# A change to a kernel

A Trainium2 kernel in raw Bass. Each change is traced through the code before it is run; then its result is given, and at the end why.

## The inputs

From the reference program:

~~~python
D_MODEL = 1024
BATCH = 1
SEQ = 256
DEPTH = 2
N_META = 16
Q_BLOCK = 128
ROPE_THETA = 500000.0
RMS_EPS = 1e-6
MLA_HEADS = 8
MLA_NOPE = 64
MLA_ROPE = 32
MLA_V = 64
MLA_Q_RANK = 384
MLA_KV_RANK = 256
DIFF_HEADS = 4
DIFF_DH = 64
DIFF_ROPE = DIFF_DH // 4
D_FF = -(-(8 * D_MODEL) // (3 * 256)) * 256
COL_Q_LAT = MLA_Q_RANK
COL_KV_LAT = MLA_KV_RANK
COL_K_ROPE = MLA_ROPE
COL_DIFF_Q = DIFF_HEADS * 2 * DIFF_DH
COL_DIFF_K = DIFF_HEADS * 2 * DIFF_DH
COL_DIFF_V = DIFF_HEADS * 2 * DIFF_DH
COL_GATE_A = D_MODEL
COL_GATE_B = D_MODEL
IN_COLS = COL_Q_LAT + COL_KV_LAT + COL_K_ROPE + COL_DIFF_Q + COL_DIFF_K + COL_DIFF_V + COL_GATE_A + COL_GATE_B
kernel_name = "hybrid_mla_diffattn_gated_block"
_drawn_inputs = setup_inputs
def setup_inputs(seed: int = 0) -> dict:
    key = jax.random.key(seed)
    ks = jax.random.split(key, 20)
    f32 = jnp.float32
    def w(k, shape, fan_in):
        return jax.random.normal(k, shape, f32) * (fan_in ** -0.5)
    def gain(k, shape):
        return 1.0 + 0.02 * jax.random.normal(k, shape, f32)
    return {
        "x": jax.random.normal(ks[0], (BATCH, SEQ, D_MODEL), f32),
        "meta_tokens": jax.random.normal(ks[1], (N_META, D_MODEL), f32),
        "norm_mix_pre": gain(ks[2], (DEPTH, D_MODEL)),
        "norm_mix_post": gain(ks[3], (DEPTH, D_MODEL)),
        "norm_ffn_pre": gain(ks[4], (DEPTH, D_MODEL)),
        "norm_ffn_post": gain(ks[5], (DEPTH, D_MODEL)),
        "w_in": w(ks[6], (DEPTH, D_MODEL, IN_COLS), D_MODEL),
        "mla_q_norm": gain(ks[7], (DEPTH, MLA_Q_RANK)),
        "mla_kv_norm": gain(ks[8], (DEPTH, MLA_KV_RANK)),
        "mla_w_uq": w(ks[9], (DEPTH, MLA_Q_RANK, MLA_HEADS * (MLA_NOPE + MLA_ROPE)), MLA_Q_RANK),
        "mla_w_ukv": w(ks[10], (DEPTH, MLA_KV_RANK, MLA_HEADS * (MLA_NOPE + MLA_V)), MLA_KV_RANK),
        "w_o_mla": w(ks[11], (DEPTH, MLA_HEADS * MLA_V, D_MODEL), MLA_HEADS * MLA_V),
        "diff_lambda": 0.1 * jax.random.normal(ks[12], (DEPTH, 4, DIFF_DH), f32),
        "diff_subln": gain(ks[13], (DEPTH, 2 * DIFF_DH)),
        "w_o_diff": w(ks[14], (DEPTH, DIFF_HEADS * 2 * DIFF_DH, D_MODEL), DIFF_HEADS * 2 * DIFF_DH),
        "w_out": w(ks[15], (DEPTH, D_MODEL, D_MODEL), D_MODEL),
        "w_gate_up": w(ks[16], (DEPTH, D_MODEL, 2 * D_FF), D_MODEL),
        "w_down": w(ks[17], (DEPTH, D_FF, D_MODEL), D_FF),
    }
def setup_inputs(seed=0):
    import zlib
    import numpy as np
    out = dict(_drawn_inputs(seed))
    spreads = {}
    factors = {'norm_ffn_post': 3.379,
     'mla_q_norm': 8.0,
     'mla_kv_norm': 7.302,
     'diff_lambda': 8.0,
     'diff_subln': 7.788}
    for name, (base, spread) in spreads.items():
        noise = np.random.default_rng([zlib.crc32(name.encode()), seed]).standard_normal(out[name].shape)
        drawn = base * np.exp(spread * noise) if base else spread * noise
        out[name] = __import__('jax').numpy.asarray(drawn.astype(out[name].dtype))
    for name, factor in factors.items():
        out[name] = (out[name] * factor).astype(out[name].dtype)
    return out
~~~

## The kernel

This version passes the check below. Parts that the changes do not touch are left out, as marked.

~~~python
import concourse.bass as bass
from concourse import mybir
from contextlib import ExitStack
import math
import numpy as np
P = 128
D_MODEL, SEQ, DEPTH, N_META = 1024, 256, 2, 16
TOK = SEQ + N_META
MLA_HEADS, NOPE, ROPE, MLA_V = 8, 64, 32, 64
Q_RANK, KV_RANK = 384, 256
DIFF_HEADS, DIFF_DH = 4, 64
DIFF_ROPE = DIFF_DH // 4
D_FF = -(-(8 * D_MODEL) // (3 * 256)) * 256
THETA, EPS = 500000.0, 1e-6
MLA_SCALE = 1.0 / math.sqrt(NOPE + ROPE)
DIFF_SCALE = 1.0 / math.sqrt(DIFF_DH)
LAM_INIT = [0.8 - 0.6 * math.exp(-0.3 * l) for l in range(DEPTH)]
MASKED = -1e30
KC = D_MODEL // P
QC, KVC = Q_RANK // P, KV_RANK // P
FC = D_FF // P
HW = NOPE + ROPE
DOWN_SPLIT = (6, 6, 5, 5)
HALF = D_MODEL // 2
TAIL = 8
SLOT = 8 * P
RING, RAW, AHEAD, BANKS = 8, 4, 6, 4
# ... lines 28 to 49 left out
        "down": [0, 0, 0, 1] * KC}
TURNS = [("uq", 0), ("dv", 0), ("uq", 1), ("dv", 1), ("uq", 2), ("dv", 2), ("ukv", 0), ("dv", 3), ("ukv", 1)]
O_DQ = Q_RANK + KV_RANK + ROPE
O_DK = O_DQ + DIFF_HEADS * 2 * DIFF_DH
O_DV = O_DK + DIFF_HEADS * 2 * DIFF_DH
O_G = O_DV + DIFF_HEADS * 2 * DIFF_DH
G_MIXPRE, G_MIXPOST, G_FFNPRE, G_FFNPOST, G_Q, G_KV, G_SUB = 0, 8, 16, 24, 32, 35, 37
# ... lines 57 to 62 stand in the diff
def ends_of(l, name):
    return [1] * (FC - TAIL) + [0] * TAIL if name == "down" and l == DEPTH - 1 else ENDS[name]
class Plan:
    def __init__(self):
        self.slot, self.tile, self.name_of = {}, {}, []
        self.slot_done, self.tile_done = [], []
        done = 0
# ... lines 70 to 84 left out
        for t, (l, name) in enumerate(self.name_of):
# ... lines 86 to 88 left out
        self.bank, self.before = [], []
        last = {}
        for t, (l, name) in enumerate(self.name_of):
# ... lines 92 to 103 left out
        for l in range(DEPTH):
            for k in range(NORMS):
                if k in CHUNKS and (l or k != PRE_MIX):
                    K = l * NORMS + k
                    self.sq0[K], self.add0[K] = s, a
                    for c in range(1, CHUNKS[k]):
# ... lines 110 to 113 left out
                        users.append(("sum", K) if last else ("add", a))
                    s += CHUNKS[k]
def build_trunk(nc: bass.Bass, xT, x_rows, first_weights, weights, lam_in, consts, gain_rows, out):
# ... lines 117 to 120 left out
    with ctx:
# ... lines 122 to 129 left out
        (w_raw, w_hi, w_lo, x_sb, hh, hl, y, rstd_h, rstd_q, acc, sq, rc_d, rs_d, rc_q, rs_q,
         cst, identb, maskb, small, lat, tres), at = place(base, [
            ("w_raw", [P, RAW, SLOT], f32), ("w_hi", [P, RING, SLOT], f32r), ("w_lo", [P, RING, SLOT], f32r),
            ("x_sb", [P, GAIN_COLS + KC * TOK], f32), ("h_hi", [P, KC, TOK], f32r), ("h_lo", [P, KC, TOK], f32r),
# ... lines 134 to 138 left out
            ("small", [P, 104], f32), ("lat", [P, 2, TOK], f32),
            ("tres", [P, TOK], f32)])
        lat_tmp_at = at - 4 * 3 * TOK
        r = x_sb[:, GAIN_COLS:].rearrange("p (k t) -> p k t", k=KC)
        gain = x_sb[:, 0:DEPTH * GAINS].rearrange("p (l g) -> p l g", l=DEPTH)
# ... lines 144 to 149 left out
        k_t = nc.alloc_sbuf_tensor_at("k_t", [P, MLA_HEADS, TOK], f32, offset=base + 4 * ((RAW + 2 * RING) * SLOT + GAIN_COLS + 3 * KC * TOK))
# ... lines 151 to 166 left out
        (x_tok, x_sq), _ = place(att0 + 4 * 16 * TOK, [("x_tok", [P, 3, D_MODEL], f32), ("x_sq", [P, 3, D_MODEL], f32)])
# ... lines 168 to 172 left out
        (gain_bc, r_tok), _ = place(_, [("gain_bc", [P, D_MODEL], f32), ("r_tok", [P, 2, D_MODEL], f32)])
        assert _ <= nc.sbuf_usable_end
        (o_tok, o_sq), _ = place(base + 4 * ((RAW + 2 * RING) * SLOT + GAIN_COLS + KC * TOK), [("o_tok", [P, 2, D_MODEL], f32), ("o_sq", [P, 2, D_MODEL], f32)])
        assert _ <= base + 4 * ((RAW + 2 * RING) * SLOT + GAIN_COLS + 3 * KC * TOK)
# ... lines 177 to 180 left out
        eps = small[:, 0:1]
        ones = small[:, 1:2]
        neglam = small[:, 2:4]
        lam_e = small[:, 4:8]
        std = [small[:, 8 + 12 * i:20 + 12 * i] for i in range(2)]
        rec = [small[:, 32 + 12 * i:44 + 12 * i] for i in range(2)]
        mx = [small[:, 56 + 4 * i:60 + 4 * i] for i in range(2)]
        sm = [small[:, 64 + 4 * i:68 + 4 * i] for i in range(2)]
        mxm = small[0:16, 72:88]
        lamp = small[:, 92:96]
        idle = small[:, 90:91]
# ... lines 192 to 200 stand in the diff
            return ctx.enter_context(nc.semaphore(name))
        piece_in = [sem(f"piece_in{q}") for q in range(len(PIECES))]
# ... lines 203 to 209 stand in the diff
        dve_step = sem("dve_step")
        warm_ready, const_ready, lam_ready, lam_exp = sem("warm_ready"), sem("const_ready"), sem("lam_ready"), sem("lam_exp")
        sq_ready, sq_added = sem("sq_ready"), sem("sq_added")
        norm_sum, norm_std, norm_rec, norm_bc, norm_ready = (sem(n) for n in ("norm_sum", "norm_std", "norm_rec", "norm_bc", "norm_ready"))
        r_ready, h_hi, h_lo = sem("r_ready"), sem("h_hi_ready"), sem("h_lo_ready")
        lat_ready_hi, lat_ready_lo = sem("lat_hi_ready"), sem("lat_lo_ready")
        rope_in, rope_done, kr_ready = sem("rope_in"), sem("rope_done"), sem("kr_ready")
        k_copied, q_placed = sem("k_copied"), sem("q_placed")
        v_ready, v_copied = sem("v_ready"), sem("v_copied")
        v_padded, probs_padded = sem("v_padded"), sem("probs_padded")
        meta_half, meta_scores, meta_shift, meta_exp = (sem(n) for n in ("meta_half", "meta_scores", "meta_shift", "meta_exp"))
        meta_probs, meta_pt, meta_copied = sem("meta_probs"), sem("meta_pt"), sem("meta_copied")
        probs_first = sem("probs_first")
        scores_ready, negmax_ready, exp_ready, probs_ready = (sem(n) for n in ("scores_ready", "negmax_ready", "exp_ready", "probs_ready"))
        pt_ready, pt_copied, pv_ready, out_hi, out_copied = (sem(n) for n in ("pt_ready", "pt_copied", "pv_ready", "out_hi", "out_copied"))
        od_squared, od_ready, od_hi_ready, od_lo_ready = sem("od_squared"), sem("od_ready"), sem("od_hi_ready"), sem("od_lo_ready")
        sig_ready, mix_ready, mix_hi, mix_lo = sem("sig_ready"), sem("mix_ready"), sem("mix_hi"), sem("mix_lo")
        gain_rows_in, r_turned, r_tok_ready = sem("gain_rows_in"), sem("r_turned"), sem("r_tok_ready")
        o_done, o_summed, o_biased, o_rooted, o_scaled, o_inverse, o_ready = (
            sem(n) for n in ("o_done", "o_summed", "o_biased", "o_rooted", "o_scaled", "o_inverse", "o_ready"))
        silu_done, ff_prod, ff_hi_ready, ff_lo_ready = sem("silu_done"), sem("ff_prod"), sem("ff_hi_ready"), sem("ff_lo_ready")
# ... lines 231 to 235 left out
        def emptied(engine, t, more=0):
# ... lines 237 to 242 left out
        @block.sync
        def _(sp):
            def load(n, width, i=None, per=0):
                m = n if i is None else n + per * i
                if n >= FIRST + RAW:
                    sp.wait_ge(lo_ready, m - RAW + 1)
# ... lines 249 to 257 stand in the diff
            load(5, SLOT)
            load(6, SLOT)
            sp.dma_start(cst[:, 0:P], consts[:, 0:P]).then_inc(id_in, 16)
            sp.dma_start(x_tok[:, 0:2, :], x_rows[:, 0:2 * D_MODEL].rearrange("p (c d) -> p c d", c=2)).then_inc(rows_in, 16)
            sp.dma_start(x_tok[0:N_META, 2, :], x_rows[0:N_META, 2 * D_MODEL:]).then_inc(rows_in, 16)
            sp.dma_start(cst[:, P:], consts[:, 512:C_ALL]).then_inc(tables_in, 16)
            load(7, SLOT)
            sp.dma_start(stage, consts[:, P:512 + P].rearrange("p (a b) -> p a b", a=2)[:, :, 0:256]).then_inc(mask_in, 16)
            sp.dma_start(lam_raw, lam_in).then_inc(lam_loaded, 16)
            first = FIRST + RAW
            for l in range(DEPTH):
# ... lines 269 to 271 left out
                with sp.Fori(0, whole) as i:
# ... lines 273 to 276 left out
                if l < DEPTH - 1:
                    with sp.Fori(0, KC // 2) as i:
# ... lines 279 to 281 left out
            sp.wait_ge(pe_done, plan.tile_done[plan.tile[DEPTH - 1, "out", KC - 1]])
            sp.dma_start(gain_bc[:, :], gain_rows).then_inc(gain_rows_in, 16)
            for c in range(2):
                for n in range(2):
                    cols = slice(n * HALF, (n + 1) * HALF)
                    sp.wait_ge(o_ready, 2 * c + n + 1)
                    sp.dma_start(out[c * P:(c + 1) * P, cols], o_tok[:, c, cols]).then_inc(out_done, 16)
            sp.wait_ge(out_done, 16 * 4)
        @block.scalar
        def _(act):
            def split(n, i=None, per=0):
# ... lines 293 to 298 left out
                act.activation(w_hi[:, n % RING, :], w_raw[:, n % RAW, :], ACT.Copy).then_inc(hi_ready, 1)
            def square(K, c, src, t0):
                if c == 0:
                    if K >= 3:
                        act.wait_ge(norm_sum, K - 2)
                    dst = acc[:, K % 2, t0:]
                else:
                    if plan.sq_free[K, c]:
                        how, value = plan.sq_free[K, c]
                        act.wait_ge(sq_added if how == "add" else norm_sum, value)
                    dst = sq[:, plan.sq_place[K, c], t0:]
                act.activation(dst, src, ACT.Square).then_inc(sq_ready, 1)
            def root(K, bank, width, t0, heads=1, col=0):
# ... lines 312 to 315 left out
                act.activation(std[K % 2][:, 0:n], ps[bank][:, col:col + n], ACT.Sqrt, bias=eps, scale=1.0 / width).then_inc(norm_std, 1)
            def boundary(b, K, g, l):
                t0 = boundary_from(b)
                for c in range(KC):
                    act.wait_ge(r_ready, KC * (b - 1) + c + 1)
                    act.activation(hh[:, c, t0:], r[:, c, t0:], ACT.Copy, scale=gain[:, l, g + c:g + c + 1]).then_inc(h_hi, 1)
                    square(K, c, r[:, c, t0:], t0)
            act.wait_ge(const_ready, 1)
# ... lines 324 to 330 stand in the diff
                a, b = PIECES[i]
                ins = act.activation(w_hi[:, 0:FIRST, a * P:b * P], piece_of(w_first, a, b), ACT.Copy)
                if b == KC:
# ... lines 334 to 344 stand in the diff
            first_hi(6, 7)
            piece_split(5)
            split(FIRST)
            split(FIRST + 1)
            split(FIRST + 2)
            act.wait_ge(rows_in, 32)
            for c, (a, b) in enumerate(KEYS):
                n = b - a
                act.activation(x_sq[0:n, c, :], x_tok[0:n, c, :], ACT.Square, accum_out=x_sum[0:n, c:c + 1]).then_inc(row_squared, 1)
            act.wait_ge(row_squared, len(KEYS))
            act.activation(std[0][:, 0:len(KEYS)], x_sum, ACT.Sqrt, bias=eps, scale=1.0 / D_MODEL).then_inc(norm_std, 1)
            for l in range(DEPTH):
                t0, K0 = T0(l), NORMS * l
                S = lambda name, i=0: plan.slot[l, name, i]
                TL = lambda name, i=0: plan.tile[l, name, i]
                if l:
                    root(K0 + PRE_MIX, 7, D_MODEL, 0)
                for i in range(6):
                    split(S("lat") + i + HI_AHEAD)
                    if i == 5:
                        continue
# ... lines 366 to 369 left out
                    act.activation(lat_hi[:, i, c0:], lat[:, i % 2, c0:], ACT.Copy,
                                   scale=gain[:, l, G_Q + i:G_Q + i + 1]).then_inc(lat_ready_hi, 1)
# ... lines 372 to 395 left out
                def v_evac(g):
# ... lines 397 to 399 left out
                    for c, (a, b) in enumerate(KEYS):
# ... lines 401 to 405 left out
                def exps(u):
                    maps = [(4, 0, 0), (5, 1, 2)] if u < DIFF_HEADS else [(4 + u % 2, u % 2, 0)]
                    for m, (bank, e, s) in enumerate(maps):
                        act.wait_ge(negmax_ready, MAPS * l + first_map(u) + m + 1)
                        for part, (a, b) in enumerate(((B0, B1), (A0, A1))):
                            scale = DIFF_SCALE if u < DIFF_HEADS else pscale[:, part:part + 1]
                            last = act.activation(e_t[:, e, a:b], ps[bank][:, a:b], ACT.Exp, bias=mx[u % 2][:, s + part:s + part + 1],
                                                  scale=scale, accum_out=sm[u % 2][:, s + part:s + part + 1])
# ... lines 414 to 425 left out
                for i in range(16):
                    u = i - 4
                    if u < 0:
# ... lines 429 to 438 left out
                        elif l == 0:
                            act.wait_ge(meta_shift, 1)
                            act.activation(pm[:, 1, 0:128], pm[:, 0, 0:128], ACT.Exp, scale=pscale[0:16, 2:3])
                            act.activation(pm[:, 1, 128:256], pm[:, 0, 128:256], ACT.Exp, scale=DIFF_SCALE).then_inc(meta_exp, 1)
                        continue
# ... lines 444 to 451 left out
                    if u == UNITS - 1:
                        act.activation(idle_act, eps, ACT.Sqrt)
                    pt_evac(u)
                    if u == 5:
                        act.wait_ge(out_copied, UNITS * l + 4)
                        act.activation(b_t[:, :, t0:], od[:, :, t0:], ACT.Square).then_inc(od_squared, 1)
# ... lines 458 to 464 left out
                for i in range(2, 4):
                    split(S("oa") + i + HI_AHEAD)
                    for d in range(2 * i - 4, 2 * i - 2):
                        act.wait_ge(od_ready, DIFF_HEADS * l + d + 1)
                        act.activation(od_hi[:, d, t0:], od[:, d, t0:], ACT.Copy, scale=gsub[:, l:l + 1]).then_inc(od_hi_ready, 1)
                def square_tile(K, t, m):
                    if m == KC - 2:
                        act.activation(idle_act, eps, ACT.Sqrt)
# ... lines 473 to 488 left out
                root(K0 + POST_MIX, 7, D_MODEL, t0)
                boundary(2 * l + 1, K0 + PRE_FFN, G_FFNPRE, l)
                root(K0 + PRE_FFN, 7, D_MODEL, t0)
# ... lines 492 to 505 left out
                def hi_ff(j, i=None):
                    p = 0 if i is None else 4 * i
                    act.wait_ge(ff_prod, FC * l + j + 1 + p)
                    dst = ff_hi[:, j, t0:] if i is None else ff_hi[:, bass.ds(4 * i + j, 1), t0:]
                    src = pbuf[:, j % 2, t0:] if i is None else pbuf[:, j % 2:j % 2 + 1, t0:]
                    act.activation(dst, src, ACT.Copy).then_inc(ff_hi_ready, 1)
# ... lines 512 to 518 left out
                if l < DEPTH - 1:
# ... lines 520 to 523 left out
                    root(K0 + POST_FFN, 7, D_MODEL, t0)
                    boundary(2 * l + 2, K0 + NORMS + PRE_MIX, G_MIXPRE, l + 1)
            split(SD + HI_AHEAD)
            act.wait_ge(r_turned, 1)
            for q in range(4):
                c, n = q // 2, q % 2
                act.activation(r_tok[:, c, n * HALF:(n + 1) * HALF], ps[4 + q][:, :], ACT.Copy).then_inc(r_tok_ready, 1)
                split(SD + 1 + q + HI_AHEAD)
# ... lines 532 to 545 stand in the diff
                for c in range(1, CHUNKS[K % NORMS] - (K in PE_ADDS)):
                    pool.wait_ge(sq_ready, plan.sq0[K] + c + 1)
                    if c > 1:
                        pool.wait_ge(sq_added, plan.add0[K] + c - 1)
                    pool.tensor_tensor(acc[:, K % 2, t0:], acc[:, K % 2, t0:], sq[:, plan.sq_place[K, c], t0:], ALU.add).then_inc(sq_added, 1)
            def rope_add(l, i, dst, src):
                if i == 0:
# ... lines 553 to 556 left out
                pool.tensor_tensor(dst, dst, src, ALU.add).then_inc(rope_done, 1)
# ... lines 558 to 564 left out
            for l in range(DEPTH):
# ... lines 566 to 580 left out
                for m in range(KC):
                    emptied(pool, plan.tile[l, "ob", m])
                    pool.tensor_tensor(gates[:, 8 + m, t0:], gates[:, 8 + m, t0:], gates[:, m, t0:], ALU.add).then_inc(mix_ready, 1)
                sum_squares(K0 + POST_MIX, t0)
                sum_squares(K0 + PRE_FFN, t0)
                def product(j, i=None):
# ... lines 587 to 593 left out
                    pool.tensor_tensor(pbuf[:, j % 2, t0:], sbuf_[:, j % 2, t0:], ubuf[:, j % 2, t0:], ALU.mult).then_inc(ff_prod, 1)
# ... lines 595 to 603 left out
        def _(dve):
# ... lines 605 to 611 left out
            def split(n, i=None, per=0):
# ... lines 613 to 616 left out
                dve.tensor_tensor(w_lo[:, n % RING, :], w_raw[:, n % RAW, :], w_hi[:, n % RING, :].bitcast(f32),
# ... lines 618 to 624 left out
            def take(K, bank, dst, t0):
                dve.wait_ge(norm_bc, K + 1)
                dve.tensor_copy(dst[:, t0:], ps[bank][:, 64 + t0:64 + TOK]).then_inc(norm_ready, 1)
            def evac(t, dst, factor, rows=slice(0, P), t0=0):
                dve.wait_ge(pe_done, plan.tile_done[t])
                dve.tensor_tensor(dst, ps[bank_of(t)][rows, t0:TOK], factor, ALU.mult).then_inc(tile_free, 1)
            def lo_part(b, c, g, l, t0):
                dve.wait_ge(h_hi, KC * b + c + 1)
                dve.scalar_tensor_tensor(out=hl[:, c, t0:], in0=r[:, c, t0:], scalar=gain[:, l, g + c:g + c + 1],
                                         in1=hh[:, c, t0:].bitcast(f32), op0=ALU.mult, op1=ALU.subtract).then_inc(h_lo, 1)
            def residual(b, K, gp, lp, t0):
                parts, made = (tres, rstd_q), {}
                def product(c):
                    if c >= 2:
                        dve.wait_ge(r_ready, KC * (b - 1) + c - 1)
                    ins = dve.scalar_tensor_tensor(out=parts[c % 2][:, t0:], in0=y[:, c, t0:], scalar=gain[:, lp, gp + c:gp + c + 1],
                                                   in1=ps[7][:, 64 + t0:64 + TOK], op0=ALU.mult, op1=ALU.mult)
# ... lines 642 to 645 left out
                def add(c):
# ... lines 647 to 650 left out
                    dve.tensor_tensor(r[:, c, t0:], r[:, c, t0:], parts[c % 2][:, t0:], ALU.add).then_inc(r_ready, 1)
                product(0)
                add(0)
                product(1)
                add(1)
                for c in range(2, KC):
                    product(c)
                    lo_part(b, c - 2, *nxt(b), t0)
                    add(c)
# ... lines 660 to 664 left out
            dve.memset(eps, EPS).then_inc(const_ready, 1)
            dve.memset(ones, 1.0)
            dve.memset(identb[:, :], 0.0).then_inc(warm_ready, 1)
            def piece_split(i):
                a, b = PIECES[i]
                if b == KC:
                    dve.wait_ge(hi_ready, FIRST)
                else:
                    dve.wait_ge(piece_hi, i + 1)
                ins = dve.tensor_tensor(w_lo[:, 0:FIRST, a * P:b * P], piece_of(w_first, a, b), w_hi[:, 0:FIRST, a * P:b * P].bitcast(f32), ALU.subtract)
                if b == KC:
                    ins.then_inc(lo_ready, FIRST)
# ... lines 677 to 683 stand in the diff
            split(FIRST)
            split(FIRST + 1)
            split(FIRST + 2)
            recip(PRE_MIX, 0)
            take(PRE_MIX, 7, rstd_h, 0)
            def lambda_sums():
# ... lines 690 to 693 left out
                after(step(dve.tensor_tensor(prod, pairs[:, :, 0, :], pairs[:, :, 1, :], ALU.mult)))
                dve.reduce_sum(lamp, prod, AX.X).then_inc(lam_ready, 1)
            def lambdas():
                dve.wait_ge(lam_exp, 1)
                for l in range(DEPTH):
# ... lines 699 to 701 left out
                    step(dve.tensor_scalar(gsub[:, l:l + 1], gain[:, l, G_SUB:G_SUB + 1], 1.0 - LAM_INIT[l], None, ALU.mult))
                after(steps[0])
                dve.memset(idle, 0.0).then_inc(const_ready, 1)
            for l in range(DEPTH):
                t0, K0 = T0(l), NORMS * l
                S = lambda name, i=0: plan.slot[l, name, i]
                TL = lambda name, i=0: plan.tile[l, name, i]
# ... lines 709 to 713 left out
                def rotary_factors():
                    for dst, tab in ((rc_d, cos_d), (rs_d, sin_d)):
                        step(dve.tensor_tensor(dst[:, :], rstd_h[:, :], tab, ALU.mult))
                    for dst, tab in ((rc_q, cos_m), (rs_q, sin_m)):
                        v = step(dve.tensor_tensor(dst[64:96, :], rstd_h[64:96, :], tab[64:96, :], ALU.mult))
                    after(v)
                for i in range(5):
# ... lines 721 to 729 left out
                    dve.scalar_tensor_tensor(out=lat_lo[:, i, c0:], in0=lat[:, i % 2, c0:], scalar=gain[:, l, G_Q + i:G_Q + i + 1],
                                             in1=lat_hi[:, i, c0:].bitcast(f32), op0=ALU.mult, op1=ALU.subtract).then_inc(lat_ready_lo, 1)
# ... lines 732 to 739 left out
                v = step(dve.tensor_tensor(b_t[64:96, 0, :], ps[bank_of(t)][64:96, 0:TOK], rs_q[64:96, :], ALU.mult))
                evac(t, krope[64:96, :], rc_q[64:96, :], rows=slice(64, 96))
# ... lines 742 to 744 left out
                def query_scales(K, n):
                    dve.wait_ge(norm_rec, K + 1)
                    col = rec[K % 2]
                    step(dve.tensor_scalar(pscale[:, 0:1], col[:, n - 1:n], MLA_SCALE, None, ALU.mult))
                    v = step(dve.tensor_scalar(pscale[:, 1:2], col[:, n - 2:n - 1], MLA_SCALE, None, ALU.mult))
                    if n == 3:
                        dve.tensor_scalar(pscale[:, 2:3], col[:, 0:1], MLA_SCALE, None, ALU.mult)
                    after(v)
                    dve.tensor_scalar(nscale, pscale[:, 0:2], -1.0, None, ALU.mult).then_inc(norm_ready, 1)
                for st, base_c in (("dq", 0), ("dk", 4)):
# ... lines 755 to 758 left out
                    for i in range(4):
# ... lines 760 to 762 left out
                        v = step(dve.tensor_tensor(b[:, i, c0:], ps[bank_of(t)][:, c0:TOK], rs_d[:, c0:], ALU.mult))
# ... lines 764 to 775 left out
                for st, i in TURNS:
# ... lines 777 to 789 left out
                    elif i == 0:
                        for j in range(2):
                            t = TL("uq", j)
                            dve.wait_ge(pe_done, plan.tile_done[t])
                            products = step(dve.tensor_tensor(rot["uq"][:, j, t0:], ps[bank_of(t)][:, t0:TOK], sin_m[:, t0:], ALU.mult))
# ... lines 795 to 799 left out
                def negmax(u):
# ... lines 801 to 803 left out
                    for m, (bank, e, s) in enumerate(unit_maps(u)):
# ... lines 805 to 808 left out
                        if u < DIFF_HEADS:
                            dve.tensor_scalar(mx[u % 2][:, s:s + 2], mx[u % 2][:, s:s + 2], -DIFF_SCALE, None, ALU.mult).then_inc(negmax_ready, 1)
                        else:
                            dve.tensor_tensor(mx[u % 2][:, s:s + 2], mx[u % 2][:, s:s + 2], nscale, ALU.mult).then_inc(negmax_ready, 1)
                def probs(u):
# ... lines 814 to 819 left out
                    step(dve.tensor_scalar(e_t[:, e, B0:B1], e_t[:, e, B0:B1], s[:, 0:1], None, ALU.mult))
# ... lines 821 to 830 left out
                    for part, (a, b), done in ((1, (A0, A1), probs_first), (0, (B0, B1), probs_ready)):
                        dve.scalar_tensor_tensor(out=e_t[:, 0, a:b], in0=e_t[:, 1, a:b], scalar=s[:, 2 + part:3 + part],
                                                 in1=e_t[:, 0, a:b], op0=ALU.mult, op1=ALU.add).then_inc(done, 1)
# ... lines 834 to 843 left out
                for i in range(16):
                    u = i - 4
                    if u < 0:
# ... lines 847 to 851 left out
                        if i == 3 and l == 0:
# ... lines 853 to 863 left out
                            v = step(dve.tensor_scalar(mxm[:, 12:16], mxm[:, 12:16], neglam[0:16, 0:1], None, ALU.mult))
                            after(v)
                            v = step(dve.tensor_tensor(m3(pm[:, 2, :]), m3(pm[:, 1, :]), mxm[:, :, None].to_broadcast([16, 16, 16]), ALU.mult))
                            after(v)
                            dve.tensor_tensor(pm[:, 2, 128:192], pm[:, 2, 128:192], pm[:, 2, 192:256], ALU.add).then_inc(meta_probs, 1)
# ... lines 869 to 871 left out
                        continue
# ... lines 873 to 882 left out
                for m in range(KC):
# ... lines 884 to 886 left out
                    if m == 2:
                        dve.wait_ge(norm_bc, K + 1)
                        for d in range(DIFF_HEADS):
                            dve.tensor_tensor(od[:, d, t0:], ps[4 + d][:, 64 + t0:64 + TOK], od[:, d, t0:], ALU.mult).then_inc(od_ready, 1)
                    if m in (4, 5):
                        for d in (2 * m - 8, 2 * m - 7):
                            dve.wait_ge(od_hi_ready, DIFF_HEADS * l + d + 1)
                            dve.scalar_tensor_tensor(out=od_lo[:, d, t0:], in0=od[:, d, t0:], scalar=gsub[:, l:l + 1],
                                                     in1=od_hi[:, d, t0:].bitcast(f32), op0=ALU.mult, op1=ALU.subtract).then_inc(od_lo_ready, 1)
# ... lines 896 to 927 left out
                def pair(j, i=None, first=False):
# ... lines 929 to 934 left out
                    for k, buf in ((0, gbuf), (1, ubuf)):
# ... lines 936 to 938 left out
                        dve.tensor_tensor(buf[:, j % 2, t0:], ps[bank_of(t + k + (0 if i is None else RING))][:, t0:TOK], rstd_h[:, t0:], ALU.mult).then_inc(tile_free, 1)
# ... lines 940 to 943 left out
                def lo_ff(j, i=None):
                    p = 0 if i is None else 4 * i
                    dve.wait_ge(ff_hi_ready, FC * l + j + 1 + p)
                    at_j = slice(j, j + 1) if i is None else bass.ds(4 * i + j, 1)
# ... lines 948 to 962 left out
                    recip(K0 + POST_FFN, t0)
                    dve.wait_ge(norm_bc, K0 + POST_FFN + 1)
                    residual(2 * l + 2, K0 + POST_FFN, G_FFNPOST, l, t0)
            for k in range(FC):
                split(S("down") + k + AHEAD)
            dve.wait_ge(gain_rows_in, 16)
# ... lines 969 to 983 stand in the diff
        @block.tensor
        def _(pe):
            def slot_ready(n, i=None):
                pe.wait_ge(lo_ready, n + 1 + (0 if i is None else RING * i))
            def bank_free(t, i=None, per=0):
                if i is not None:
# ... lines 990 to 992 left out
            def block(t, n, at, width, hi, lo, t0, first, last, ahead=0):
                dst = ps[bank_of(t + ahead)][0:width, t0:TOK]
                wh, wl = (w[:, n % RING, at:at + width] for w in (w_hi, w_lo))
                pe.matmul(dst, wh, hi, start=first, stop=False)
                pe.matmul(dst, wh, lo, start=False, stop=False)
                return pe.matmul(dst, wl, hi, start=False, stop=last)
            def tile(t, n, at, width, src, t0, i=None, per=0, inside=None):
                bank_free(t, i, per)
                for k, (a, b) in enumerate(src):
                    if inside and k in inside:
                        inside[k]()
                    mm = block(t, n, at + k * width, width, a, b, t0, k == 0, k == len(src) - 1, ahead=0 if i is None else per)
                mm.then_inc(pe_done, 1)
            def first_tiles(tiles, ready):
# ... lines 1007 to 1010 left out
                def low(k):
                    pe.wait_ge(lo_sem, base + k + 1)
                    for t, n, src, t0 in tiles:
                        mm = pe.matmul(ps[bank_of(t)][:, t0:TOK], w_hi[:, n % RING, k * P:(k + 1) * P], src[k][1],
                                       start=False, stop=k == KC - 1)
                        if k == KC - 1:
                            mm.then_inc(pe_done, 1)
                for k in range(KC):
                    pe.wait_ge(hi_sem, base + k + 1)
                    for t, n, src, t0 in tiles:
                        for q, w in enumerate((w_hi, w_lo)):
# ... lines 1022 to 1026 left out
            def start_tiles(src):
                for i, (a, b) in enumerate(PIECES):
                    for k in range(a, b):
# ... lines 1030 to 1034 left out
                        for t in range(FIRST):
                            pe.matmul(ps[t][:, :TOK], w_hi[:, t, k * P:(k + 1) * P], src[k][0], start=k == 0, stop=False)
                    for k in range(a, b):
                        pe.wait_ge(h_lo, k + 1)
                        for t in range(FIRST):
                            pe.matmul(ps[t][:, :TOK], w_hi[:, t, k * P:(k + 1) * P], src[k][1], start=False, stop=False)
# ... lines 1041 to 1044 left out
                    for k in range(a, b):
                        for t in range(FIRST):
                            mm = pe.matmul(ps[t][:, :TOK], w_lo[:, t, k * P:(k + 1) * P], src[k][0], start=False, stop=k == KC - 1)
                            if k == KC - 1:
                                mm.then_inc(pe_done, 1)
            def first_spread():
                pe.wait_ge(id_in, 16)
                pe.wait_ge(norm_rec, 1)
                for c, (a, _) in enumerate(KEYS):
                    mm = pe.transpose(ps[7][:, 64 + a:64 + a + P], rec[0][:, c:c + 1].to_broadcast([P, P]), ident)
                mm.then_inc(norm_bc, 1)
            def sums(a, bank, col, srcs, count=True, last_ready=None):
                chunks = token_chunks(a)
                for s, src in enumerate(srcs):
                    if s:
                        last_ready()
                    for c, (t_a, _) in enumerate(chunks):
                        last = s == len(srcs) - 1 and c == len(chunks) - 1
                        mm = pe.matmul(ps[bank][:, col + c:col + c + 1], src[:, t_a:t_a + P], ones, start=s == 0 and c == 0, stop=last)
                if count:
                    mm.then_inc(norm_sum, 1)
# ... lines 1066 to 1073 left out
            def spread(K, bank, t0, col=0, count=True):
                for c, (a, _) in enumerate(token_chunks(t0)):
                    mm = pe.transpose(ps[bank][:, 64 + a:64 + a + P], rec[K % 2][:, col + c:col + c + 1].to_broadcast([P, P]), ident)
                if count:
                    mm.then_inc(norm_bc, int(count))
# ... lines 1079 to 1091 left out
            for l in range(DEPTH):
                t0, K0 = T0(l), NORMS * l
                S = lambda name, i=0: plan.slot[l, name, i]
                TL = lambda name, i=0: plan.tile[l, name, i]
# ... lines 1096 to 1130 left out
                def v_transposes(g):
# ... lines 1132 to 1139 left out
                    for c, (a, b) in enumerate(KEYS):
                        for s in range(4):
                            if g == 0:
                                mm = pe.transpose(ps[4 + c][0:b - a, s * P:(s + 1) * P], dv_t[:, s, a:b], ident)
                            else:
                                mm = pe.transpose(ps[4 + c][0:b - a, s * MLA_V:(s + 1) * MLA_V], kv_t[NOPE:, 4 * (g - 1) + s, a:b], ident[NOPE:, NOPE:])
                    mm.then_inc(v_ready, 1)
# ... lines 1147 to 1156 left out
                def meta_rows():
# ... lines 1158 to 1160 left out
                    for m, (q, k) in enumerate(maps):
                        mm = pe.matmul(ps[7][0:16, 16 * m:16 * m + 16], q, k[:, 0:16], start=False, stop=m == 15)
                        if m == 11:
                            mm.then_inc(meta_half, 1)
                            pe.wait_ge(meta_half, 1)
                    mm.then_inc(meta_scores, 1)
                def meta_transposes():
                    pe.wait_ge(meta_probs, 1)
                    for u in range(UNITS):
                        m = 8 + u if u < DIFF_HEADS else u - DIFF_HEADS
                        mm = pe.matmul(ps[7][0:16, 256 + 16 * u:272 + 16 * u], pm[:, 2, 16 * m:16 * m + 16], ident[0:16, 0:16],
                                       start=True, stop=True)
                    mm.then_inc(meta_pt, 1)
# ... lines 1174 to 1191 left out
                def transposes(u):
# ... lines 1193 to 1199 left out
                    for end, src in ((T_A1 + 16, A0 + P), (T_A0 + P, A0), (T_B2 + 16, B0 + 2 * P), (T_B0 + P, B0), (T_B1 + P, B0 + P)):
                        if u < DIFF_HEADS and end == T_B2 + 16:
                            pe.wait_ge(probs_ready, UNITS * l + u + 1)
                        mm = pe.transpose(ps[6][:, end - P:end], e[:, src:src + P], ident)
                    mm.then_inc(pt_ready, 1)
# ... lines 1205 to 1242 left out
                def two_half_tiles(st, src, chunk_ready):
# ... lines 1244 to 1246 left out
                    for k in range(4):
                        chunk_ready(k)
                        for m in range(2):
                            mm = block(TL(st) + m, S(st), (m * 4 + k) * P, P, *src[k], t0, k == 0, k == 3)
                            if k == 3:
                                mm.then_inc(pe_done, 1)
# ... lines 1253 to 1286 left out
                if l == DEPTH - 1:
                    continue
                d0, dt = S("down"), TL("down")
                for m in range(KC):
# ... lines 1291 to 1293 left out
                    for j, cnt in enumerate(DOWN_SPLIT):
                        n = d0 + 4 * m + j
                        slot_ready(n)
                        for q in range(cnt):
                            if m == 0:
                                pe.wait_ge(ff_lo_ready, FC * l + k + 1)
                            mm = block(t, n, q * P, P, ff_hi[:, k, t0:], ff_lo[:, k, t0:], t0, k == 0, k == FC - 1)
                            k += 1
                        mm.then_inc(pe_done, 1)
                post_norm(K0 + POST_FFN)
            for q in range(4):
                a, f0 = N_META + P * (q // 2), 4 * (q % 2)
                for f in range(4):
# ... lines 1307 to 1317 stand in the diff
            emptied(pe, g_last - 1)
            for k in range(FC - TAIL):
                slot_ready(d0 + k)
                pe.wait_ge(ff_lo_ready, FC * (DEPTH - 1) + k + 1)
                for c in range(2):
                    for n in range(2):
                        mm = part(k, c, n)
                mm.then_inc(pe_done, 1)
            for k in range(FC - TAIL, FC):
                slot_ready(d0 + k)
                pe.wait_ge(ff_lo_ready, FC * (DEPTH - 1) + k + 1)
                for n in range(2):
# ... lines 1330 to 1338 stand in the diff
    inv = (np.float32(THETA) ** (-np.arange(0, rot, 2, dtype=np.float32) / np.float32(rot))).astype(np.float32)
    ang = (np.arange(TOK, dtype=np.float32)[:, None] * inv[None, :]).astype(np.float32)
    c, s = np.cos(ang).T.astype(np.float32), np.sin(ang).T.astype(np.float32)
    cos, sin = np.ones((P, TOK), np.float32), np.zeros((P, TOK), np.float32)
    for p0 in range(rows, P, period):
        cos[p0:p0 + half], cos[p0 + half:p0 + rot] = c, c
        sin[p0:p0 + half], sin[p0 + half:p0 + rot] = s, -s
# ... lines 1346 to 1356 left out
def pack_weights(w_in, w_uq, w_ukv, w_oa, w_ob, w_out, w_gu, w_down):
# ... lines 1358 to 1367 left out
    for l in range(DEPTH):
        S = lambda name, i=0: plan.slot[l, name, i]
# ... lines 1370 to 1376 left out
        cols = np.concatenate([heads[:, :, NOPE:].reshape(Q_RANK, -1), heads[:, :, :NOPE].reshape(Q_RANK, -1)], axis=1)
        for i in range(3):
            put(S("uq", i), [blocks(cols, 0, QC, j * P, P) for j in (2 * i, 2 * i + 1)])
# ... lines 1380 to 1392 left out
        if l == DEPTH - 1:
            for k in range(FC):
                put(S("down") + k, [blocks(w_down[l], k, k + 1, 0, D_MODEL)])
            continue
        for m in range(KC):
            k = 0
            for j, cnt in enumerate(DOWN_SPLIT):
# ... lines 1400 to 1402 left out
def kernel(x, meta_tokens, norm_mix_pre, norm_mix_post, norm_ffn_pre, norm_ffn_post, w_in, mla_q_norm,
# ... lines 1404 to 1406 left out
    A = lambda a: np.asarray(a)
    tokens = np.concatenate([A(meta_tokens), A(x)[0]], axis=0)
    x_t = tokens.T.reshape(KC, P, TOK).transpose(1, 0, 2).reshape(P, KC * TOK)
    cols = [A(g).reshape(DEPTH, -1, P) for g in (norm_mix_pre, norm_mix_post, norm_ffn_pre, norm_ffn_post,
                                                 mla_q_norm, mla_kv_norm, diff_subln)]
    gains = np.concatenate(cols, axis=1).transpose(2, 0, 1).reshape(P, DEPTH * GAINS)
    x_t = np.concatenate([gains, np.zeros((P, GAIN_COLS - DEPTH * GAINS), np.float32), x_t], axis=1)
    x_rows = np.zeros((3 * P, D_MODEL), np.float32)
    x_rows[:TOK] = tokens
    x_rows = x_rows.reshape(3, P, D_MODEL).transpose(1, 0, 2).reshape(P, 3 * D_MODEL)
    lam = np.broadcast_to(A(diff_lambda).reshape(1, DEPTH * 4 * DIFF_DH), (P, DEPTH * 4 * DIFF_DH))
    packed = pack_weights(A(w_in), A(mla_w_uq), A(mla_w_ukv), A(w_o_mla), A(w_o_diff), A(w_out), A(w_gate_up), A(w_down))
    gain_rows = np.broadcast_to(A(norm_ffn_post)[DEPTH - 1][None, :], (P, D_MODEL))
# ... lines 1420 to 1426 left out
    out = nc.dram_tensor("out_tokens", (SEQ, D_MODEL), f32, kind="ExternalOutput").ap()
    build_trunk(nc, *ins, out)
    r = _run(nc, [arrays], core_ids=[0])
    return r.results[0]["out_tokens"].reshape(1, SEQ, D_MODEL)
~~~

## The check

Each version is built for the chip and then run in the instruction-level simulator with its race detector on. The run must end, and the outputs must be finite and agree with the reference within bounds. A version can fail by a data race, a semaphore race, a deadlock, NaN or inf, wrong values, a read of memory that it has not written, or a refusal by the build. The simulator fills memory that was never written with NaN and refuses most reads of bytes that still belong to an earlier tile.

## Change 1, to the kernel above

~~~diff
--- before.py
+++ after.py
@@ -57,6 +57,9 @@
 GAINS = 38
 GAIN_COLS = 80
 FIRST = 4
+X_PARTS = [(0, 1), (1, 2), (2, 4), (4, 6), (6, 8)]
+O_PARTS = [(0, 0, 512), (0, 512, 1024), (1, 0, 512), (1, 512, 768), (1, 768, 1024)]
+X_OF = [0, 1, 2, 2, 3, 3, 4, 4]
 PIECES = [(0, 1), (1, 2), (2, 3), (3, 4), (4, 6), (6, 8)]
 C_ID, C_MASK, C_MASKM, C_COSD, C_SIND, C_COSM, C_SINM = 0, 128, 256, 512, 784, 1056, 1328
 C_ALL = 1600
@@ -192,9 +195,9 @@
         idle_act = small[:, 91:92]
         gsub = small[:, 88:90]
         pscale, nscale = small[:, 96:99], small[:, 99:101]
-        o_sum = small[:, 8:12]
+        o_sum = small[:, 8:13]
         x_sum = small[:, 56:59]
-        o_bias, o_std, o_rec = small[:, 12:14], small[:, 14:16], small[:, 16:18]
+        o_bias, o_std, o_rec = small[:, 20:23], small[:, 24:26], small[:, 28:30]
         lam_raw = gates.rearrange("p a b -> p (a b)")[:, 12 * TOK:12 * TOK + 4 * DEPTH * DIFF_DH]
         ps = [ctx.enter_context(nc.psum_tensor(f"bank{i}", [P, 512], f32)) for i in range(8)]
         def sem(name):
@@ -203,7 +206,7 @@
         rows_in, row_squared = sem("rows_in"), sem("row_squared")
         piece_hi, piece_lo = sem("piece_hi"), sem("piece_lo")
         raw_in = [sem(f"raw_in{i}") for i in range(RAW)]
-        x_in = [sem(f"x_in{q}") for q in range(4)]
+        x_in = [sem(f"x_in{q}") for q in range(5)]
         id_in, tables_in, mask_in, lam_loaded, out_done = (sem(n) for n in ("id_in", "tables_in", "mask_in", "lam_loaded", "out_done"))
         hi_ready, lo_ready = sem("hi_ready"), sem("lo_ready")
         pe_done, tile_free, act_free = sem("pe_done"), sem("tile_free"), sem("act_free")
@@ -249,9 +252,10 @@
                 src = weights[bass.ds(m * P, P), 0:width] if i is not None else weights[m * P:(m + 1) * P, 0:width]
                 sp.dma_start(w_raw[:, n % RAW, 0:width], src).then_inc(raw_in[n % RAW], 16)
             for i, (a, b) in enumerate(PIECES):
-                if a % 2 == 0:
-                    xs = slice(GAIN_COLS + a * TOK if a else 0, GAIN_COLS + (a + 2) * TOK)
-                    sp.dma_start(x_sb[:, xs], xT[:, xs]).then_inc(x_in[a // 2], 16)
+                if a in (0, 1, 2, 4, 6):
+                    q = X_OF[a]
+                    xs = slice(GAIN_COLS + a * TOK if a else 0, GAIN_COLS + X_PARTS[q][1] * TOK)
+                    sp.dma_start(x_sb[:, xs], xT[:, xs]).then_inc(x_in[q], 16)
                 ws = slice(FIRST * P * a, FIRST * P * b)
                 sp.dma_start(w_first[:, ws], first_weights[:, ws]).then_inc(piece_in[i], 16)
             load(4, SLOT)
@@ -324,7 +328,7 @@
             act.activation(idle_act, eps, ACT.Sqrt)
             def first_hi(*chunks):
                 for c in chunks:
-                    act.wait_ge(x_in[c // 2], 16)
+                    act.wait_ge(x_in[X_OF[c]], 16)
                     act.activation(hh[:, c, :], r[:, c, :], ACT.Copy, scale=gain[:, 0, G_MIXPRE + c:G_MIXPRE + c + 1]).then_inc(h_hi, 1)
             def piece_split(i):
                 act.wait_ge(piece_in[i], 16)
@@ -334,11 +338,13 @@
                     ins.then_inc(hi_ready, FIRST)
                 else:
                     ins.then_inc(piece_hi, 1)
-            first_hi(0, 1)
+            first_hi(0)
             piece_split(0)
+            first_hi(1)
             piece_split(1)
-            first_hi(2, 3)
+            first_hi(2)
             piece_split(2)
+            first_hi(3)
             piece_split(3)
             first_hi(4, 5)
             piece_split(4)
@@ -532,14 +538,14 @@
             for k in range(5, FC):
                 split(SD + k + HI_AHEAD)
             act.activation(idle_act, eps, ACT.Sqrt)
-            for c in range(2):
-                for n in range(2):
-                    act.wait_ge(o_done, 2 * c + n + 1)
-                    act.activation(o_sq[:, c, n * HALF:(n + 1) * HALF], ps[2 * c + n][:, :], ACT.Square,
-                                   accum_out=o_sum[:, 2 * c + n:2 * c + n + 1]).then_inc(o_summed, 1)
-                act.wait_ge(o_summed, 2 * c + 2)
-                act.wait_ge(o_biased, c + 1)
-                act.activation(o_std[:, c:c + 1], o_sum[:, 2 * c + 1:2 * c + 2], ACT.Sqrt, bias=o_bias[:, c:c + 1], scale=1.0 / D_MODEL).then_inc(o_rooted, 1)
+            for q, (c, a, b) in enumerate(O_PARTS):
+                act.wait_ge(o_done, q + 1)
+                act.activation(o_sq[:, c, a:b], ps[2 * c + a // HALF][:, a % HALF:a % HALF + b - a], ACT.Square,
+                               accum_out=o_sum[:, q:q + 1]).then_inc(o_summed, 1)
+                if b == D_MODEL:
+                    act.wait_ge(o_summed, q + 1)
+                    act.wait_ge(o_biased, (1, 3)[c])
+                    act.activation(o_std[:, c:c + 1], o_sum[:, q:q + 1], ACT.Sqrt, bias=o_bias[:, 2 * c:2 * c + 1], scale=1.0 / D_MODEL).then_inc(o_rooted, 1)
         @block.gpsimd
         def _(pool):
             def sum_squares(K, t0):
@@ -677,7 +683,7 @@
                 else:
                     ins.then_inc(piece_lo, 1)
             for i, (a, b) in enumerate(PIECES):
-                dve.wait_ge(x_in[a // 2], 16)
+                dve.wait_ge(x_in[X_OF[a]], 16)
                 for c in range(a, b):
                     lo_part(0, c, G_MIXPRE, 0, 0)
                 piece_split(i)
@@ -969,15 +975,21 @@
             dve.wait_ge(r_tok_ready, 4)
             for c in range(2):
                 halves = [slice(n * HALF, (n + 1) * HALF) for n in range(2)]
-                for n, cols in enumerate(halves):
-                    dve.wait_ge(o_summed, 2 * c + n + 1)
-                    if n == 0:
-                        dve.tensor_scalar(o_bias[:, c:c + 1], o_sum[:, 2 * c:2 * c + 1], 1.0 / D_MODEL, EPS, ALU.mult, ALU.add).then_inc(o_biased, 1)
-                    dve.tensor_tensor(o_tok[:, c, cols], ps[2 * c + n][:, :], gain_bc[:, cols], ALU.mult).then_inc(o_scaled, 1)
+                for q, (d, a, b) in enumerate(O_PARTS):
+                    if d != c:
+                        continue
+                    dve.wait_ge(o_done if b == D_MODEL else o_summed, q + 1)
+                    dve.tensor_tensor(o_tok[:, c, a:b], ps[2 * c + a // HALF][:, a % HALF:a % HALF + b - a], gain_bc[:, a:b], ALU.mult).then_inc(o_scaled, 1)
+                    if q in (0, 2):
+                        dve.tensor_scalar(o_bias[:, q // 2:q // 2 + 1], o_sum[:, q:q + 1], 1.0 / D_MODEL, EPS, ALU.mult, ALU.add).then_inc(o_biased, 1)
+                    if q == 3:
+                        dve.wait_ge(o_biased, 2)
+                        dve.scalar_tensor_tensor(out=o_bias[:, 2:3], in0=o_sum[:, 3:4], scalar=1.0 / D_MODEL, in1=o_bias[:, 1:2],
+                                                 op0=ALU.mult, op1=ALU.add).then_inc(o_biased, 1)
                 dve.wait_ge(o_rooted, c + 1)
                 dve.reciprocal(o_rec[:, c:c + 1], o_std[:, c:c + 1]).then_inc(o_inverse, 1)
                 dve.wait_ge(o_inverse, c + 1)
-                dve.wait_ge(o_scaled, 2 * c + 2)
+                dve.wait_ge(o_scaled, (2, 5)[c])
                 for cols in halves:
                     dve.scalar_tensor_tensor(out=o_tok[:, c, cols], in0=o_tok[:, c, cols], scalar=o_rec[:, c:c + 1], in1=r_tok[:, c, cols],
                                              op0=ALU.mult, op1=ALU.add).then_inc(o_ready, 1)
@@ -1307,11 +1319,11 @@
                     mm = pe.transpose(ps[4 + q][:, f * P:(f + 1) * P], r[:, f0 + f, a:a + P], ident)
             mm.then_inc(r_turned, 1)
             d0, g_last = S("down"), TL("gu") + 2 * FC
-            def part(k, c, n):
+            def part(k, c, n, a=0, b=HALF):
                 at, n0 = N_META + P * c, (d0 + k) % RING
                 x_hi, x_lo = ff_hi[:, k, at:at + P], ff_lo[:, k, at:at + P]
-                wh, wl = (w[:, n0, n * HALF:(n + 1) * HALF] for w in (w_hi, w_lo))
-                dst = ps[2 * c + n][:, :]
+                wh, wl = (w[:, n0, n * HALF + a:n * HALF + b] for w in (w_hi, w_lo))
+                dst = ps[2 * c + n][:, a:b]
                 pe.matmul(dst, x_hi, wh, start=k == 0, stop=False)
                 pe.matmul(dst, x_hi, wl, start=False, stop=False)
                 return pe.matmul(dst, x_lo, wh, start=False, stop=k == FC - 1)
@@ -1330,9 +1342,9 @@
                     mm = part(k, 0, n)
                     if k == FC - 1:
                         mm.then_inc(o_done, 1)
-            for n in range(2):
+            for n, a, b in ((0, 0, HALF), (1, 0, HALF // 2), (1, HALF // 2, HALF)):
                 for k in range(FC - TAIL, FC):
-                    mm = part(k, 1, n)
+                    mm = part(k, 1, n, a, b)
                 mm.then_inc(o_done, 1)
 def rope_table(rot, rows, period):
     half = rot // 2
~~~

### Trace

1. The diff, hunk by hunk.
- Constants: `X_PARTS` (5 ranges of x chunks), `O_PARTS` (5 output parts q0..q4), `X_OF` (chunk to semaphore).
- `small`: `o_sum` grows to columns 8:13; `o_bias`, `o_std`, `o_rec` move to 20:23, 24:26, 28:30.
- `x_in` goes from 4 to 5 semaphores.
- SP: x loads for a in (0,1,2,4,6), each on `x_in[X_OF[a]]`.
- ACT start: `first_hi` waits on `x_in[X_OF[c]]`; chunks 0..3 interleave with `piece_split`.
- ACT tail: Square over `O_PARTS` from banks 0..3; `o_done`, `o_summed`, `o_biased`, `o_rooted`.
- DVE start: waits on `x_in[X_OF[a]]`.
- DVE tail: the wait is `o_done` for parts with `b == D_MODEL`, else `o_summed`; a three-step bias; `o_scaled` target (2,5).
- PE: `part` takes a column range; bank 3 is finished in two halves; `o_done` reaches 5.

2. Do the x loads cover every chunk, and does each reader wait on the right one? With TOK = 272 and GAIN_COLS = 80: a=0 loads columns 0:352 (gains and chunk 0) on `x_in[0]`; a=1 loads 352:624 on `x_in[1]`; a=2 loads 624:1168 (chunks 2,3) on `x_in[2]`; a=3 loads nothing; a=4 loads 1168:1712 on `x_in[3]`; a=6 loads 1712:2256 on `x_in[4]`. The total 80 + 8·272 = 2256 is covered. Each semaphore has one DMA and is waited at 16. ACT chunk 3 waits `x_in[X_OF[3]]` = `x_in[2]`, chunk 7 waits `x_in[4]`. DVE piece (4,6) waits `x_in[3]`, piece (3,4) waits `x_in[2]`. The gains arrive with `x_in[0]`, which both engines wait on first. Every read follows its load.

3. Does the ACT reorder break counts or close a cycle? `h_hi` still increments in chunk order 0..7, so `dve.wait_ge(h_hi, KC * b + c + 1)` names chunk c. `piece_hi` increments in piece order. The printed ACT waits here are on DMA semaphores only, so no cycle forms through them. PE's first waits in `start_tiles` (lines 1030 to 1034) are left out.

4. The `small` columns. `std[0]` is 8:20, `std[1]` is 20:32, `rec[0]` starts at 32. The new ranges 8:13, 20:23, 24:26, 28:30 are disjoint, but they now alias `std[1]`. Its last printed writer is `root` on ACT; its reader is `recip` on DVE, whose body is left out. `o_bias` is written by DVE after `o_summed`, which ACT raises after all its `root` calls; the last `recip` lies a whole FFN earlier, with `norm_rec` and `norm_bc` waits between. `o_std` is written by ACT after `o_biased`. These chains order the reuse.

5. PE tail counts and flags. `o_done` = 1 at bank 0, 2 at bank 1, 3 at bank 2 (`(0, 0, HALF)`), 4 at `ps[3][:, 0:256]`, 5 at `ps[3][:, 256:512]`. `O_PARTS` maps q3 = (1,512,768) to `ps[2+1][:, 0:256]` and q4 to `ps[3][:, 256:512]`, matching. `start=k == 0` fires only in the first loop over the full bank; the tail has k = 14..21 (FC = 22, TAIL = 8), so no written-bits are cleared.

6. Bias arithmetic and first writes. c=0: DVE writes `o_bias[:, 0:1]` at q0 (`o_biased` = 1); ACT at q1 waits 1 and reads `o_bias[:, 0:1]`. c=1: q2 writes `o_bias[:, 1:2]` (2); q3 waits 2, then writes `o_bias[:, 2:3]` = sum3/D + bias1 (3); ACT at q4 waits 3 and reads `o_bias[:, 2:3]`. `o_sum[:, 3:4]` is read after `o_summed` ≥ 4. `o_scaled` reaches 2 after c=0 and 5 after c=1. All three operands of the new `scalar_tensor_tensor` are SBUF from partition 0. No wait is unreachable and the values are right.

7. Bank 1 at q1: are ACT and DVE still kept apart? The removed line was `dve.wait_ge(o_summed, 2 * c + n + 1)`, which held each DVE read of a bank until ACT's Square of it completed. Now q1 = (0,512,1024) has `b == D_MODEL`, so DVE runs `dve.wait_ge(o_done, 2)` and then `tensor_tensor` reads `ps[1][:, 0:512]`. ACT runs `act.wait_ge(o_done, 2)` and its Square reads `ps[1][:, 0:512]`. DVE's earlier wait is `o_summed` ≥ 1, which covers only bank 0. ACT's wait on `o_biased` ≥ 1 comes after its Square, and that increment is q0's. Both reads are released by one increment, on all 128 partitions of one bank. The Trainium skill, in "PSUM — Partial Sum Buffer", states that any two different engines on one bank and quadrant at once raise a collision error, a ScalarE read against a VectorE read included. Nothing orders this pair.

8. Bank 3 at q3: does splitting by columns separate PE from the readers? ACT waits `o_done` ≥ 4 and reads `ps[3][:, 0:256]`. PE, right after the matmul that carries that increment, issues 8·3 = 24 matmuls into `ps[3][:, 256:512]` with no wait in the loop: `part` has none, and the `slot_ready` calls lie in the earlier loop. DVE's q3 read of `ps[3][:, 0:256]` waits `o_summed` ≥ 4, which also does not imply `o_done` ≥ 5. The same page of the Trainium skill says disjoint columns of one bank and quadrant still collide and that guarding must go by bank, not by address. A PE write stream and two readers share bank 3 with no semaphore between them.

9. Bank 3 at q4 repeats step 7: ACT and DVE both wait `o_done` ≥ 5 and both read `ps[3][:, 256:512]`. DVE's q3 read may also overlap ACT's q4 read, since ACT waits for nothing from DVE before that Square.

10. Remaining places. Banks 0 and 2 stay clean: DVE reads them after `o_summed` 1 and 3, and PE has moved to other banks. `o_ready` still counts 4 for SP. One more semaphore and a few columns add no space concern. The `f32r` slices of 256 columns start on aligned offsets.

11. Weighing. The start-up hunks, counts and arithmetic close. At least three PSUM bank conflicts stay open, each unordered on every schedule: ACT and DVE reading bank 1 on `o_done` ≥ 2 comes first, then PE writing bank 3 while ACT reads its first half, then the shared read at q4. Even if read-against-read went unflagged, the write-against-read of step 8 would remain. The forecast is a failure by data race, a PSUM bank conflict in the output tail.

Verdict before the run: it fails with a data race (chance of passing: 6 in 100).

### Result

The version failed with a data race.

~~~text
PsumBankConflict: PSUM bank conflict (core 0): Activation READ(bank1) and the earlier DVE READ(bank1) both use PSUM bank 1, partitions 0-31, and nothing orders them: the earlier instruction is DVE instruction #965 and engine Activation is only synchronized with DVE instructions through #962.
Prior Instruction I-4065 : DVE TensorTensor wait:S[o_done]>=2 out=[dt.float32@o_tok_101_set+512:[[2048, 128], [1, 512]]] in=[dt.float32@bank1_set:[[512, 128], [1, 512]], dt.float32@gain_bc_99_set+512:[[1024, 128], [1, 512]]] op=AluOpType.mult  update:S[o_scaled]++1
Current Instruction I-1843 : ACT Activation wait:S[o_done]>=2 out=[dt.float32@o_sq_102_set+512:[[2048, 128], [1, 512]], dt.float32@small_67_set+9:[[104, 128], [1, 1]]] in=[dt.float32@bank1_set:[[512, 128], [1, 512]], 0, 1, 0] func=ActivationFunctionType.Square  update:S[o_summed]++1
~~~

## Trying a fix

Step 7: the message's DVE #965, `o_tok` from bank1, and ACT's Square both wait `o_done`>=2; ACT is synchronized only through DVE #962. Steps 8 and 9 name bank 3. Repair: DVE follows `o_summed`; the last quarter accumulates in bank 4, once `r_tok_ready`>=1 frees it.

~~~diff
--- before.py
+++ after.py
@@ -541,5 +541,5 @@
             for q, (c, a, b) in enumerate(O_PARTS):
                 act.wait_ge(o_done, q + 1)
-                act.activation(o_sq[:, c, a:b], ps[2 * c + a // HALF][:, a % HALF:a % HALF + b - a], ACT.Square,
+                act.activation(o_sq[:, c, a:b], ps[q][:, a % HALF:a % HALF + b - a], ACT.Square,
                                accum_out=o_sum[:, q:q + 1]).then_inc(o_summed, 1)
                 if b == D_MODEL:
@@ -979,6 +979,6 @@
                     if d != c:
                         continue
-                    dve.wait_ge(o_done if b == D_MODEL else o_summed, q + 1)
-                    dve.tensor_tensor(o_tok[:, c, a:b], ps[2 * c + a // HALF][:, a % HALF:a % HALF + b - a], gain_bc[:, a:b], ALU.mult).then_inc(o_scaled, 1)
+                    dve.wait_ge(o_summed, q + 1)
+                    dve.tensor_tensor(o_tok[:, c, a:b], ps[q][:, a % HALF:a % HALF + b - a], gain_bc[:, a:b], ALU.mult).then_inc(o_scaled, 1)
                     if q in (0, 2):
                         dve.tensor_scalar(o_bias[:, q // 2:q // 2 + 1], o_sum[:, q:q + 1], 1.0 / D_MODEL, EPS, ALU.mult, ALU.add).then_inc(o_biased, 1)
@@ -1324,15 +1324,15 @@
                 x_hi, x_lo = ff_hi[:, k, at:at + P], ff_lo[:, k, at:at + P]
                 wh, wl = (w[:, n0, n * HALF + a:n * HALF + b] for w in (w_hi, w_lo))
-                dst = ps[2 * c + n][:, a:b]
+                dst = ps[2 * c + n + (1 if a else 0)][:, a:b]
                 pe.matmul(dst, x_hi, wh, start=k == 0, stop=False)
                 pe.matmul(dst, x_hi, wl, start=False, stop=False)
                 return pe.matmul(dst, x_lo, wh, start=False, stop=k == FC - 1)
             emptied(pe, g_last - 1)
+            pe.wait_ge(r_tok_ready, 1)
             for k in range(FC - TAIL):
                 slot_ready(d0 + k)
                 pe.wait_ge(ff_lo_ready, FC * (DEPTH - 1) + k + 1)
-                for c in range(2):
-                    for n in range(2):
-                        mm = part(k, c, n)
+                for c, n, a, b in ((0, 0, 0, HALF), (0, 1, 0, HALF), (1, 0, 0, HALF), (1, 1, 0, HALF // 2), (1, 1, HALF // 2, HALF)):
+                    mm = part(k, c, n, a, b)
                 mm.then_inc(pe_done, 1)
             for k in range(FC - TAIL, FC):
~~~

Each of the five parts now has its own bank, written by PE, then read by ACT, then by DVE. Bank 4 gets its own start at k = 0. The semaphore totals stay. The new risk is a cycle: PE waits for ACT's first `r_tok` copy, which follows `split(SD + HI_AHEAD)`; that split likely needs only a slot freed before the down tiles. The reused `small` columns were never reached by the failed run's tail, a smaller risk. Chance of passing: 86 in 100.

The patched version passed the check.

The run bears out separate banks with DVE behind `o_summed`, and PE's wait closes no cycle; it was not run on a chip. This cures the fault. It gives up DVE's product beside ACT's Square at q1 and q4; the PE wait holds all banks, though only bank 4 needs it. The forecast guessed at the left-out `HI_AHEAD`. Its "never reached" is false: DVE's write of `small` column 20 precedes #965.

## Why change 1 failed

The rule is in the Trainium skill, "PSUM — Partial Sum Buffer": two engines on one bank and 32-partition quadrant at once collide, reads against reads included. It reports a hardware error and wrong data, so on the chip the run can end with that error when the reads overlap. Before the change, `dve.wait_ge(o_summed, 2 * c + n + 1)` and whole-bank `part(k, 1, n)` kept these banks safe.

The trace in hindsight. Step 7 decided it. Two steps overstate. Step 4 lists four ranges and says "they now alias `std[1]`"; `o_sum` at 8:13 lies in `std[0]` (8:20), only the other three in `std[1]`. Step 9 says ACT "waits for nothing from DVE before that Square"; ACT waits `o_biased` ≥ 1 at q1, which precedes DVE's q3 read, so the overlap stays open. Step 4's ordering of `recip` rested on left-out lines, and step 3 left PE's first waits unchecked. The first run settles that read against read is flagged. The patched version keeps the start-up hunks of steps 2 and 3, the columns of step 4, the `o_done` counts of step 5 and the bias arithmetic of step 6, and passes with them; it replaces step 5's banks and flags for bank 3's two halves. It also removes the bank 3 conflicts of steps 8 and 9, which the failing run did not report, so no run settles whether the check would have flagged them.

To carry over. When a change moves a PSUM reader's wait from another reader's completion semaphore to the producer's, check whether two engines are now released onto the same bank and quadrant by one increment. When a bank is finished in column halves, check that no reader of the same quadrant can run while PE still writes the other half.
